# A change to a kernel

A Trainium2 kernel in raw Bass. Each change is traced through the code before it is run; then its result is given, and at the end why.

## The inputs

From the reference program:

~~~python
D_MODEL = 1024
BATCH = 1
SEQ = 1024
DEPTH = 1
DEC_BATCH = 8
DEC_SEQ = 8
PAST_LEN = 1024
PAGE_SIZE = 128
ATT_HEAD_DIM = 64
ATT_GROUPS = ((128, 1), (512, 4), (2048, 16))
N_ATT_GROUPS = 3
ATT_HEADS_PER_GROUP = 4
ATT_HEADS = N_ATT_GROUPS * ATT_HEADS_PER_GROUP
ATT_WIDTH = ATT_HEADS * ATT_HEAD_DIM
ATT_OUT_WIDTH = ATT_HEADS_PER_GROUP * ATT_HEAD_DIM
ATT_BLOCK = 128
ALIBI_MAX_EXP = 8.0
HG_HEADS = 4
HG_DK = 128
HG_DV = 128
HG_KW = HG_HEADS * HG_DK
HG_VW = HG_HEADS * HG_DV
HG_CHUNK = 64
PEER_HEADS = 8
PEER_NKEYS = 128
PEER_EXPERTS = PEER_NKEYS * PEER_NKEYS
PEER_DHALF = 128
PEER_DQ = 2 * PEER_DHALF
PEER_TOPK = 16
PEER_BLOCK = 256
N_MOD = 6
NORM_EPS = 1e-6
IN_SPLITS = (ATT_WIDTH, ATT_WIDTH, ATT_WIDTH, HG_KW, HG_VW, HG_KW, HG_VW, D_MODEL, D_MODEL)
IN_COLS = sum(IN_SPLITS)
kernel_name = "hybrid_dilated_attn_hgrn2_peer_adaln_step"
F32 = jnp.float32
_drawn_inputs = setup_inputs
def setup_inputs(seed: int = 0) -> dict:
    key = jax.random.key(seed)
    ks = jax.random.split(key, 32)
    def nrm(k, shape, scale):
        return jax.random.normal(k, shape, F32) * scale
    def buf_shape(window):
        return (DEPTH, DEC_BATCH, min(window, PAST_LEN), ATT_HEADS_PER_GROUP, ATT_HEAD_DIM)
    D = D_MODEL
    return {
        "x_prompt": nrm(ks[0], (BATCH, SEQ, D), 1.0),
        "x_sample": nrm(ks[1], (DEC_BATCH, DEC_SEQ, D), 1.0),
        "cache_k0": nrm(ks[2], buf_shape(ATT_GROUPS[0][0]), 1.0),
        "cache_v0": nrm(ks[3], buf_shape(ATT_GROUPS[0][0]), 1.0),
        "cache_k1": nrm(ks[4], buf_shape(ATT_GROUPS[1][0]), 1.0),
        "cache_v1": nrm(ks[5], buf_shape(ATT_GROUPS[1][0]), 1.0),
        "cache_k2": nrm(ks[6], buf_shape(ATT_GROUPS[2][0]), 1.0),
        "cache_v2": nrm(ks[7], buf_shape(ATT_GROUPS[2][0]), 1.0),
        "state_hgrn": nrm(ks[8], (DEPTH, DEC_BATCH, HG_HEADS, HG_DK, HG_DV), 0.3),
        "c_prompt": nrm(ks[9], (BATCH, D), 1.0),
        "c_sample": nrm(ks[10], (DEC_BATCH, D), 1.0),
        "ada_w": nrm(ks[11], (DEPTH, D, N_MOD * D), 0.5 * D ** -0.5),
        "ada_b": nrm(ks[12], (DEPTH, N_MOD * D), 0.02),
        "norm1_g": 1.0 + nrm(ks[13], (DEPTH, D), 0.02),
        "w_in": nrm(ks[14], (DEPTH, D, IN_COLS), D ** -0.5),
        "w_att_branch": nrm(ks[15], (DEPTH, ATT_OUT_WIDTH, D), ATT_OUT_WIDTH ** -0.5),
        "w_hg_branch": nrm(ks[16], (DEPTH, HG_VW, D), HG_VW ** -0.5),
        "w_out": nrm(ks[17], (DEPTH, D, D), D ** -0.5),
        "hg_lower_bound": nrm(ks[18], (DEPTH + 1, HG_KW), 0.1),
        "hg_norm_g": 1.0 + nrm(ks[19], (DEPTH, HG_DV), 0.02),
        "norm2_g": 1.0 + nrm(ks[20], (DEPTH, D), 0.02),
        "peer_wq": nrm(ks[21], (DEPTH, D, PEER_HEADS * PEER_DQ), D ** -0.5),
        "peer_subkeys": nrm(ks[22], (DEPTH, PEER_HEADS, 2, PEER_NKEYS, PEER_DHALF), PEER_DHALF ** -0.5),
        "peer_u": nrm(ks[23], (DEPTH, PEER_EXPERTS, D), D ** -0.5),
        "peer_v": nrm(ks[24], (DEPTH, PEER_EXPERTS, D), 0.5),
        "final_norm_g": 1.0 + nrm(ks[25], (D,), 0.02),
    }
def setup_inputs(seed=0):
    import zlib
    import numpy as np
    out = dict(_drawn_inputs(seed))
    spreads = {}
    factors = {'norm1_g': 2.856, 'hg_norm_g': 8.0, 'norm2_g': 17.681, 'final_norm_g': 7.749}
    for name, (base, spread) in spreads.items():
        noise = np.random.default_rng([zlib.crc32(name.encode()), seed]).standard_normal(out[name].shape)
        drawn = base * np.exp(spread * noise) if base else spread * noise
        out[name] = __import__('jax').numpy.asarray(drawn.astype(out[name].dtype))
    for name, factor in factors.items():
        out[name] = (out[name] * factor).astype(out[name].dtype)
    return out
~~~

## The kernel

This version passes the check below. Parts that the changes do not touch are left out, as marked.

~~~python
from contextlib import ExitStack
import numpy as np
import concourse.bass as bass
from concourse import mybir
F32 = mybir.dt.float32
F16 = mybir.dt.float16
U32 = mybir.dt.uint32
ALU = mybir.AluOpType
ACT = mybir.ActivationFunctionType
AX = mybir.AxisListType.X
P = 128
D = 1024
KD = D // P
SEQ = 1024
NB, NT = 8, 8
NS = NB * NT
# ... lines 17 to 21 left out
GW = HPG * DH
# ... lines 23 to 27 left out
HEADS, KEYS, TOPK, DHALF = 8, 128, 16, 128
# ... lines 29 to 96 left out
SCRATCH = {
    "mod": ([9, 6 * D], F32), "proj_n": ([TOK, NATC], F32), "proj_t": ([TRC, TOK], F32),
# ... lines 99 to 105 left out
        self.eng, self.sem, self.base, self.n = eng, sem, 0, 0
# ... lines 107 to 123 left out
    def sem(self, name):
        handle = self.nc.alloc_semaphore(name=name)
        self.sems.append(handle)
        return handle
# ... lines 128 to 140 left out
SPLIT = 64.0
def first_norm(pr, h_hi, h_lo, ct_hi, ct_lo):
    nc, t = pr.nc, pr.t
    CW, CHUNKS, RING, TILES, BANKS, TMP = 512, 4, 3, PT + 1, 5, 3
    UNITS = 2 * KD + 1
    (c_in, v_in, sig, silu, c_tr, ct, sq, ms, ln, rexp, newton, scaled, hi, lo, mod, biased, mstep, modulated, turned, tmp_done,
     hi_done, lo_done) = (pr.sem(f"fn_{n}") for n in (
         "c", "v", "sig", "silu", "ctr", "ct", "sq", "ms", "ln", "rexp", "newton", "scaled", "hi", "lo", "mod", "biased",
         "mstep", "modulated", "turned", "tmp", "hidone", "lodone"))
    x_in = [pr.sem(f"fn_xin{j}") for j in range(PT // 2 + 1)]
    w_in = [pr.sem(f"fn_win{c}") for c in range(CHUNKS)]
    w_v = t["ada_w"][0].rearrange("(k p) n -> p k n", p=P)
    with ExitStack() as cx:
# ... lines 154 to 156 left out
        w = [sb(f"w{s}", [P, KD, CW]) for s in range(RING)]
        w_hi, w_lo = ([sb(f"{n}{s}", [P, KD, CW], F16) for s in range(2)] for n in ("whi", "wlo"))
# ... lines 159 to 169 left out
        def _(sp):
            def load(c):
                sp.dma_start(w[c % RING][:, :, :], w_v[:, :, c * CW:(c + 1) * CW]).then_inc(w_in[c], 16)
# ... lines 173 to 184 left out
        def _(pool):
            pool.dma_start(rows[0:2 * KD, :], t["ada_b"][0, 0:2 * D].rearrange("(k p) -> k p", p=P)).then_inc(v_in, 16)
            pool.dma_start(rows[2 * KD:3 * KD, :], t["norm1_g"][0].rearrange("(k p) -> k p", p=P)).then_inc(v_in, 16)
        @block.tensor
        def _(pe):
            def modulations(c):
                for half in range(2):
# ... lines 192 to 198 left out
                    mm.then_inc(mod, 1)
# ... lines 200 to 224 left out
            for c in range(1, CHUNKS):
# ... lines 226 to 229 left out
        def _(act):
            def high(c):
                act.wait_ge(w_in[c], 16)
                for half in range(2):
                    a = slice(half * 256, half * 256 + 256)
                    if c >= 2:
                        act.wait_ge(mod, 2 * (c - 2) + half + 1)
                    nc.scalar.activation(w_hi[c % 2][:, :, a], w[c % RING][:, :, a], ACT.Copy, scale=SPLIT).then_inc(hi, 1)
# ... lines 238 to 241 left out
            high(0)
# ... lines 243 to 252 left out
            for c in range(1, CHUNKS):
                high(c)
            act.wait_ge(modulated, 2)
            for u in range(UNITS - 1):
# ... lines 257 to 259 left out
                nc.scalar.activation(tmp[u % TMP][:, :], p_t[u % BANKS][:, :], ACT.Identity, bias=shf[:, k, 0:1],
                                     scale=scl[:, k, 0:1]).then_inc(tmp_done, 1)
        @block.vector
        def _(dve):
            def low(c):
                for half in range(2):
                    a = slice(half * 256, half * 256 + 256)
                    dve.wait_ge(hi, 2 * c + half + 1)
                    nc.vector.scalar_tensor_tensor(w_lo[c % 2][:, :, a], w[c % RING][:, :, a], SPLIT, w_hi[c % 2][:, :, a],
                                                   ALU.mult, ALU.subtract).then_inc(lo, 1)
# ... lines 270 to 277 left out
            low(0)
# ... lines 279 to 291 left out
            for c in range(1, CHUNKS):
                low(c)
            over = lambda v: v.unsqueeze(2).broadcast_to([P, KD, 9])
            dve.wait_ge(biased, 2)
            dve.wait_ge(mod, 4)
            nc.vector.scalar_tensor_tensor(shf[:, :, :], p_m[0][:, :, :], 1.0 / SPLIT, over(vecs[:, 0:KD]), ALU.mult, ALU.add)\
                .then_inc(modulated, 1)
            dve.wait_ge(mod, 8)
            nc.vector.scalar_tensor_tensor(scl[:, :, :], p_m[1][:, :, :], 1.0 / SPLIT, over(vecs[:, KD:2 * KD]), ALU.mult, ALU.add)\
# ... lines 301 to 309 left out
            for u in range(UNITS - 1):
                cols = slice(u // KD * 512, u // KD * 512 + 512)
                parts(u, h_hi[:, u % KD, cols], h_lo[:, u % KD, cols], tmp[u % TMP][:, :])
            u = UNITS - 1
            by_seq = lambda v: v.rearrange("p (k b t) -> p k b t", k=KD, b=NB)
            mods = lambda v: v[:, :, 1:9].unsqueeze(3).broadcast_to([P, KD, NB, NT])
# ... lines 316 to 319 left out
            nc.vector.tensor_tensor(y, by_seq(p_t[u % BANKS][:, :]), mods(scl), ALU.mult).then_inc(mstep, 1)
            dve.wait_ge(mstep, 2)
            nc.vector.tensor_tensor(y, y, mods(shf), ALU.add).then_inc(tmp_done, 1)
# ... lines 323 to 325 left out
def load_modulation(pr, eng, buf, ix, landed):
    cols = slice(ix * D, (ix + 1) * D)
    eng.dma_start(buf[0][:, :], pr.t["mod"][0, cols].partition_broadcast(P)).then_inc(landed, 16)
    for b in range(NB):
        eng.dma_start(buf[1][b * NT:(b + 1) * NT, :], pr.t["mod"][1 + b, cols].partition_broadcast(NT)).then_inc(landed, 16)
def norm_modulate(pr, tag, prompt_src, sample_src, gain, scale_ix, shift_ix, h_hi, h_lo, ht=None):
    nc, t = pr.nc, pr.t
    TILES = PT + 1
# ... lines 334 to 337 left out
    with ExitStack() as cx:
# ... lines 339 to 353 left out
        def _(sp):
# ... lines 355 to 358 left out
            sp.dma_start(g_b[:, :], gain.partition_broadcast(P)).then_inc(mod_in, 16)
# ... lines 360 to 380 left out
        def _(dve):
# ... lines 382 to 401 left out
            def low_part(n, s, rows):
                dve.wait_ge(hi_done, n + 1)
                cols = bass.ds(n * P, rows)
                nc.vector.tensor_tensor(h_lo[:, :, cols], p_t[s][:, :, 0:rows], h_hi[:, :, cols], ALU.subtract).then_inc(lo_done, 1)
# ... lines 406 to 435 left out
def window_copies(pr):
# ... lines 437 to 439 left out
    for g, (w, _) in enumerate(GROUPS):
        for name, j in (("k", 1), ("v", 2)):
            cols = slice(natural(j, g), natural(j, g) + GW)
            dst, old = flat(t[f"{name}{g}_s"][0]), flat(t[f"cache_{name}{g}"][0])
            each = NB if w == P else 1
            copies += [(flat(t[f"{name}{g}_p"][0])[0], t["proj_n"][SEQ - w:SEQ, cols]),
                       (dst[:, w - NT:], t["proj_n"][SEQ:TOK, cols].rearrange("(b t) c -> b t c", t=NT))]
# ... lines 447 to 454 left out
def project_features(pr, tag, h_hi, h_lo, w_v, col0, cols, dst, row0, cw):
    nc = pr.nc
    ct, chunks = cw // P, cols // cw
    assert chunks % 2 == 0 and chunks * cw == cols
    w_in = [pr.sem(f"{tag}_win{s}") for s in range(2)]
    hi_done, lo_done, product, evacuated, stored, st_free = (pr.sem(f"{tag}_{n}") for n in (
        "hi", "lo", "product", "evac", "stored", "stfree"))
    with ExitStack() as cx:
        w = [cx.enter_context(nc.sbuf_tensor(f"{tag}_w{s}", [P, KD, cw], F32)) for s in range(2)]
        w_hi, w_lo = ([cx.enter_context(nc.sbuf_tensor(f"{tag}_{n}{s}", [P, KD, cw], F16)) for s in range(2)]
# ... lines 465 to 469 left out
        def _(sp):
            def load(c, s):
                sp.dma_start(w[s][:, :, :], w_v[:, :, bass.ds(c * cw + col0, cw)]).then_inc(w_in[s], 16)
# ... lines 473 to 494 left out
        def _(act):
            act.sem_inc(evacuated, 2)
            act.sem_inc(product, 2 * ct)
            def high(c, s):
                act.wait_ge(w_in[s], (c - s) * 8 + 16)
                act.wait_ge(product, (c + 1) * ct)
                nc.scalar.activation(w_hi[s][:, :, :], w[s][:, :, :], ACT.Copy, scale=SPLIT).then_inc(hi_done, 1)
            def step(c, s, more):
                if more:
                    high(c + 1, 1 - s)
                for j in range(ct):
# ... lines 506 to 508 left out
                    nc.scalar.activation(st[m][:, :], ps[m][:, 0:TOK], ACT.Copy, scale=1.0 / SPLIT).then_inc(evacuated, 1)
            high(0, 0)
            chunks_ahead(act, chunks, step)
        @block.vector
        def _(dve):
            def low(c, s):
                dve.wait_ge(hi_done, c + 1)
                nc.vector.scalar_tensor_tensor(w_lo[s][:, :, :], w[s][:, :, :], SPLIT, w_hi[s][:, :, :],
                                               ALU.mult, ALU.subtract).then_inc(lo_done, 1)
            with dve.Fori(0, chunks // 2) as i:
                for s in range(2):
                    low(i * 2 + s, s)
# ... lines 521 to 530 left out
NCOLS = (384,) * 6 + (512,) * 2
def natural(j, g):
    return (g * 3 + j) * GW
def project_attend(pr, h_hi, h_lo, w_v):
    nc, t = pr.nc, pr.t
    BLK, RING, BLOCKS = 8, 4, 24
    TILES = PT + 1
    CHUNKS, AHEAD_UNITS, EACH = len(NCOLS), 28, 2
    ALL_UNITS = CHUNKS * TILES
# ... lines 540 to 543 left out
    qkv_in = [pr.sem(f"pa_in{s}") for s in range(RING)]
    w_in, stored = ([pr.sem(f"pa_{n}{s}") for s in range(2)] for n in ("win", "stored"))
    src = t["proj_n"][0:SEQ, 0:3 * AW].rearrange("s (g j c) -> s j g c", j=3, g=3)
    first_col = lambda c: sum(NCOLS[:c])
    def rows_of(view, n):
        g, i, b = n // BLK, n % BLK // RING, n % RING
# ... lines 550 to 558 left out
    def landed(n):
        return sum(32 if x >= 2 * BLK else 16 for x in range(n % RING, n + 1, RING))
# ... lines 561 to 571 left out
    with ExitStack() as cx:
# ... lines 573 to 577 left out
        qkv = [sb(f"qkv{s}", [P, 3, GW]) for s in range(RING)]
        qk_t = [sb(f"qkt{s}", [P, 4, P]) for s in range(RING)]
# ... lines 580 to 593 left out
        def _(sp):
            def load_weights(c):
# ... lines 596 to 605 left out
                for at, a, e in parts:
                    sp.dma_start(w[s][:, :, at:at + e - a], w_v[:, :, a:e]).then_inc(w_in[s], 16)
            def store(c):
                s, a, cw = c % 2, first_col(c), NCOLS[c]
                sp.wait_ge(emptied, (c + 1) * TILES + 2)
                sp.dma_start(t["proj_n"][0:SEQ, a:a + cw].rearrange("(m p) c -> p m c", p=P),
                             st[s][:, 0:PT, 0:cw]).then_inc(stored[s], 16)
                sp.dma_start(t["proj_n"][SEQ:TOK, a:a + cw], st[s][0:NS, PT, 0:cw]).then_inc(stored[s], 16)
            def load(n):
                g, b = n // BLK, n % RING
# ... lines 616 to 624 left out
            store(0)
            store(1)
# ... lines 627 to 631 left out
            store(2)
            for n in range(BLOCKS):
                done = min(ALL_UNITS, AHEAD_UNITS + EACH * n) // TILES
                for c in range(min(ALL_UNITS, AHEAD_UNITS + EACH * (n - 1)) // TILES if n else 3, done):
                    store(c)
# ... lines 637 to 642 left out
            for s in range(2):
                sp.wait_ge(stored[s], CHUNKS // 2 * 32)
        @block.tensor
        def _(pe):
            def fill(u):
                c, m = u // TILES, u % TILES
                rows, cw, s = (P if m < PT else NS), NCOLS[c], c % 2
# ... lines 650 to 652 left out
                for k in range(KD):
                    for e, (h, x) in enumerate(((h_hi, w_hi), (h_hi, w_lo), (h_lo, w_hi))):
                        mm = nc.tensor.matmul(ps_f[u % 2][0:rows, 0:cw], h[:, k, m * P:m * P + rows], x[s][:, k, 0:cw],
                                              start=(k == 0 and e == 0), stop=(k == KD - 1 and e == 2))
                mm.then_inc(filled, 1)
            def turn(n):
                b = n % RING
# ... lines 660 to 665 left out
            def score(n):
                b = n % RING
                pe.wait_ge(qkt, n + 2)
                pe.wait_ge(t_done, n + 1)
                for h in range(HPG):
                    a, hp = 64 * (h % 2), h // 2
                    for kb in keys_of(n):
                        keys = qk_t[b if kb else (b - 1) % RING]
# ... lines 674 to 685 left out
            def values(n):
                b, s, kbs = n % RING, n % 2, keys_of(n)
                pe.wait_ge(pt_ready, n + 2)
                pe.wait_ge(o_done, n + 1)
                for h in range(HPG):
                    for kb in kbs:
                        v = qkv[b if kb else (b - 1) % RING][:, 2, h * DH:(h + 1) * DH]
# ... lines 693 to 717 left out
        def _(act):
            def high(c, half):
                s, cw, ks = c % 2, NCOLS[c], slice(half * 4, half * 4 + 4)
                if half == 0:
                    act.wait_ge(w_in[s], (c // 2 + 1) * 32)
                    if c >= 2:
                        act.wait_ge(filled, (c - 1) * TILES)
                nc.scalar.activation(w_hi[s][:, ks, 0:cw], w[s][:, ks, 0:cw], ACT.Copy, scale=SPLIT).then_inc(hi_done, 1)
            def empty(u):
                c, m = u // TILES, u % TILES
                rows, cw, s = (P if m < PT else NS), NCOLS[c], c % 2
# ... lines 729 to 731 left out
                nc.scalar.activation(st[s][0:rows, m, 0:cw], ps_f[u % 2][0:rows, 0:cw], ACT.Copy, scale=1.0 / SPLIT)\
                    .then_inc(emptied, 1)
            def turned(n):
                act.wait_ge(tr, n + 1)
                act.wait_ge(scored, n + 1)
                nc.scalar.copy(qk_t[n % RING][:, :, :], ps_tr[:, :, :]).then_inc(qkt, 1)
            def exps(n):
# ... lines 739 to 742 left out
                for h in range(HPG):
                    ex = nc.scalar.activation(pr_[s][:, h, k0:], sc[s][:, h, k0:], ACT.Exp, bias=nb[s][:, h:h + 1],
# ... lines 745 to 755 left out
            for c in range(2):
                for half in range(2):
                    high(c, half)
            for u in range(AHEAD_UNITS - 2):
                empty(u)
                if u % TILES == PT and u // TILES < 2:
                    for half in range(2):
                        high(u // TILES + 2, half)
# ... lines 764 to 766 left out
            for n in range(BLOCKS):
# ... lines 768 to 776 left out
                for half, c in enumerate(split_at(n)):
                    if c is not None:
                        high(c, half)
            outputs(BLOCKS - 1)
        @block.vector
        def _(dve):
            def low(c, half):
                s, cw, ks = c % 2, NCOLS[c], slice(half * 4, half * 4 + 4)
                dve.wait_ge(hi_done, 2 * c + half + 1)
                nc.vector.scalar_tensor_tensor(w_lo[s][:, ks, 0:cw], w[s][:, ks, 0:cw], SPLIT, w_hi[s][:, ks, 0:cw],
                                               ALU.mult, ALU.subtract).then_inc(lo_done, 1)
# ... lines 788 to 790 left out
                    pen = pr.c("pen0")[:, 0:2 * P]
                else:
                    pen = pr.c(f"pen{g}")[:, -2 * P:][:, k0:] if g < 2 else pr.c("pen2")
                dve.wait_ge(scored, n + 4)
                dve.wait_ge(exp_done, n + 1)
                for h in range(HPG):
                    last = nc.vector.scalar_tensor_tensor(sc[s][:, h, k0:], pen, 8.0 * SLOPES[4 * g + h],
                                                          ps_s[:, bank_of(h), k0:], ALU.mult, ALU.add)
                last.then_inc(t_done, 1)
                dve.wait_ge(t_done, n + 2)
                nc.vector.tensor_reduce(m8[s][:, :], sc[s][:, :, k0:], AX, ALU.max).then_inc(mstep, 1)
                dve.wait_ge(mstep, n + 1)
                nc.vector.tensor_scalar(nb[s][:, :], m8[s][:, :], -0.125, None, ALU.mult).then_inc(m_ready, 1)
            def probs(n):
                s = n % 2
                dve.wait_ge(p_turned, n + 3)
                dve.wait_ge(pv_done, n + 2)
                if has_prev(n):
                    cp = nc.vector.tensor_copy(p_t[s][:, :, :], ps_pt[:, :, :])
                else:
                    half = lambda x: x.rearrange("p (h k) q -> p h k q", k=2)[:, :, 1, :]
                    cp = nc.vector.tensor_copy(half(p_t[s][:, :, :]), half(ps_pt[:, :, :]))
                cp.then_inc(pt_ready, 1)
                dve.wait_ge(rec_free, n + 1)
                nc.vector.tensor_copy(rec[s][:, :, DH], m8[s][:, :])
                nc.vector.tensor_copy(rec[s][:, :, DH + 1], den[s][:, :]).then_inc(ml_done, 1)
            nc.vector.memset(qkv[RING - 1][:, :, :], 0.0).then_inc(zeroed, 1)
            nc.vector.memset(qk_t[RING - 1][:, :, :], 0.0).then_inc(zeroed, 1)
            dve.sem_inc(t_done, 1)
            dve.sem_inc(pt_ready, 1)
            dve.sem_inc(ml_done, 2)
            for c in range(4):
                for half in range(2):
                    low(c, half)
            for n in range(2):
                maxima(n)
            for n in range(BLOCKS):
                probs(n)
                if n + 2 < BLOCKS:
                    maxima(n + 2)
                for half, c in enumerate(split_at(n)):
                    if c is not None:
                        low(c, half)
        @block.gpsimd
        def _(pool):
            pool.sem_inc(rec_free, 2)
            for n in range(BLOCKS):
                g, s = n // BLK, n % 2
                pool.wait_ge(o_done, n + 2)
                pool.wait_ge(ml_done, n + 3)
                for a, e, rows in rows_of(t["att_rec"][g, 0:SEQ].rearrange("s (h c) -> s h c", h=HPG), n):
                    pool.dma_start(rows, rec[s][a:e, :, :]).then_inc(rec_stored, 16)
                pool.wait_ge(rec_stored, transfers(n) * 16)
                pool.sem_inc(rec_free, 1)
def mixer(pr):
    nc, t = pr.nc, pr.t
    w_v = t["w_in"][0].rearrange("(k p) n -> p k n", p=P)
    with nc.sbuf_tensor("h_hi1", [P, KD, TOK], F16) as h_hi, nc.sbuf_tensor("h_lo1", [P, KD, TOK], F16) as h_lo, \
            nc.sbuf_tensor("ct_hi", [P, KD, 9], F16) as ct_hi, nc.sbuf_tensor("ct_lo", [P, KD, 9], F16) as ct_lo:
        first_norm(pr, h_hi, h_lo, ct_hi, ct_lo)
        project_attend(pr, h_hi, h_lo, w_v)
        project_features(pr, "pt", h_hi, h_lo, w_v, C_ZQ, 2 * HW, t["proj_t"], 0, 2 * P)
        for stage in (attention_sample,):
            pr.clear_semaphores()
            stage(pr)
        pr.clear_semaphores()
        attention_merge(pr, ct_hi, ct_lo)
        pr.clear_semaphores()
        recurrence(pr, h_hi, h_lo, w_v)
def attention_merge(pr, ct_hi, ct_lo):
    nc, t = pr.nc, pr.t
    (top, diff, w_done, den, rden, wn, prod, att, turned, evac, stored, tfree) = (pr.sem(f"am_{n}") for n in (
        "top", "diff", "w", "den", "rden", "wn", "prod", "att", "turned", "evac", "stored", "tfree"))
    wl_done = pr.sem("am_wl")
# ... lines 865 to 870 stand in the diff
    cond_v = t["ada_w"][0].rearrange("(k p) n -> p k n", p=P)
    with ExitStack() as cx:
        sb = lambda name, shape: [cx.enter_context(nc.sbuf_tensor(f"am_{name}{s}", shape, F32)) for s in range(2)]
        rec = sb("rec", [P, 3, HPG, REC])
        mx, de, re = sb("mx", [P, HPG]), sb("de", [P, HPG]), sb("re", [P, HPG])
        w, wl = sb("w", [P, 3, HPG]), sb("wl", [P, 3, HPG])
# ... lines 877 to 883 stand in the diff
        src = t["att_rec"].rearrange("g t c -> t g c")
        sample = t["sample_rec"].rearrange("g (b h t) c -> g b h t c", h=HPG, t=NT)
        dst = t["att_t"].rearrange("(k p) t -> p k t", p=P)
        def tiles(eng, tile):
            for n in range(PT):
                tile(n, n % 2, n // 2, P)
            tile(PT, 0, PT // 2, NS)
        @block.sync
        def _(sp):
            def load_chunk(c):
                if c >= CHUNKS:
# ... lines 895 to 909 stand in the diff
                        .then_inc(rec_in[s], 16)
                    return
                for g in range(3):
                    for h in range(HPG):
                        sp.dma_start(rec[s][0:NS, g, h, :], sample[g, :, h]).then_inc(rec_in[s], 16)
            tiles(sp, load)
# ... lines 916 to 922 stand in the diff
                                                   ALU.mult, ALU.subtract).then_inc(a_lo, 1)
            def modulation(c):
# ... lines 925 to 931 stand in the diff
                m = rec[s][r, :, :, DH]
                over_g = lambda x: x.unsqueeze(1).broadcast_to([rows, 3, HPG])
                dve.wait_ge(rec_in[s], i * 16 + (16 if rows == P else 16 * 3 * HPG))
# ... lines 935 to 941 stand in the diff
                nc.vector.tensor_reduce(de[s][r, :], wl[s][r].rearrange("p g h -> p h g"), AX, ALU.add).then_inc(den, 1)
                dve.wait_ge(den, n + 1)
                nc.vector.reciprocal(re[s][r, :], de[s][r, :]).then_inc(rden, 1)
                dve.wait_ge(rden, n + 1)
                nc.vector.tensor_tensor(wl[s][r], w[s][r], over_g(re[s][r, :]), ALU.mult).then_inc(wn, 1)
                dve.wait_ge(wn, n + 1)
# ... lines 948 to 963 stand in the diff
                act.wait_ge(w_in[c % RING], (c // RING + 1) * 32)
                for half in range(2):
                    a = slice(half * 256, half * 256 + 256)
                    if c >= 2:
                        act.wait_ge(a_mod, c - 1)
                    nc.scalar.activation(cw_hi[c % 2][:, :, a], cw[c % RING][:, :, a], ACT.Copy, scale=SPLIT).then_inc(a_hi, 1)
# ... lines 970 to 994 stand in the diff
                for k in range(KD):
                    for e, (x, y) in enumerate(((ct_hi, cw_hi), (ct_hi, cw_lo), (ct_lo, cw_hi))):
                        mm = nc.tensor.matmul(ps_m[c % 2][:, :], x[:, k, :], y[c % 2][:, k, :],
                                              start=(k == 0 and e == 0), stop=(k == KD - 1 and e == 2))
                mm.then_inc(a_mod, 1)
            pe.sem_inc(turned, 2)
            tiles(pe, tile)
        @block.gpsimd
        def _(pool):
            def store(c):
# ... lines 1005 to 1018 stand in the diff
    nc, t = pr.nc, pr.t
    loaded, zeroed, new_tr, new_t, stored = (pr.sem(f"as_{n}") for n in ("loaded", "zeroed", "newtr", "newt", "stored"))
    (qbd_done, ktr, kt_done, scored, t_done, mstep, m_ready, exp_done, p_turned, pt_ready, pv_done, picked,
     rec_done, rec_free) = (pr.sem(f"as_{n}") for n in (
         "qbd", "ktr", "kt", "scored", "tdone", "mstep", "mready", "exp", "pturned", "ptready", "pv", "picked",
         "rec", "recfree"))
    kv_in = [pr.sem(f"as_in{g}") for g in range(3)]
    NKB = (1, 4, 4)
    penw = sum(W_S)
    with ExitStack() as cx:
        sb = lambda name, shape: cx.enter_context(nc.sbuf_tensor(f"as_{name}", shape, F32))
        ps = lambda name, shape: cx.enter_context(nc.psum_tensor(f"as_{name}", shape, F32))
        new = sb("new", [P, 3, 3, GW])
        new_tt = sb("newt", [P, 2, 3, 2, NS])
        kc = [sb(f"k{g}", [P, 4, NKB[g] * GW]) for g in range(3)]
        vc = [sb(f"v{g}", [P, 4, NKB[g] * GW]) for g in range(3)]
        qbd = [sb(f"qbd{g}", [P, 2, 4, HPG, NT]) for g in range(3)]
        k_t = [sb(f"kt{s}", [P, 2, 512]) for s in range(2)]
        sc, prob = sb("sc", [P, 576]), sb("prob", [P, 640])
        p_t = sb("pt", [P, 5, P])
        m8, nb, den = sb("m8", [P, 1]), sb("nb", [P, 1]), sb("den", [P, 1])
        pick, rec = sb("pick", [P, HPG, DH]), sb("rec", [P, REC])
        ps_k = ps("ps_k", [P, 2, 512])
        ps_s, ps_n = ps("ps_s", [P, 512]), ps("ps_n", [P, 512])
        ps_pt, ps_o = ps("ps_pt", [P, 5, P]), ps("ps_o", [P, GW])
        block = cx.enter_context(nc.Block("attention_sample"))
        @block.sync
        def _(sp):
            for g in range(3):
                sp.dma_start(new[0:NS, :, g, :], t["proj_n"][SEQ:TOK, g * 3 * GW:(g + 1) * 3 * GW]
                             .rearrange("s (j c) -> s j c", j=3)).then_inc(loaded, 16)
            with sp.Fori(0, 2) as i:
                for g in range(3):
                    sp.wait_ge(pv_done, i * 3 + g + 1)
                    for buf, name in ((kc, "k"), (vc, "v")):
                        src = t[f"cache_{name}{g}"][0].rearrange("b w h d -> b w (h d)")[bass.ds(i * 4, 4)]
                        if g == 0:
                            sp.dma_start(buf[g][:, :, :], src.rearrange("b p c -> p b c")).then_inc(kv_in[g], 16)
                        elif g == 1:
                            sp.dma_start(buf[g][:, :, :], src.rearrange("b (p k) c -> p b (k c)", p=P)).then_inc(kv_in[g], 16)
                        else:
                            v = src.rearrange("b (u r) c -> u b (r c)", r=16)
                            for e in range(2):
                                sp.dma_start(buf[g][64 * e:64 * e + 64, :, :],
                                             v[:, :, e * 4 * GW:(e + 1) * 4 * GW]).then_inc(kv_in[g], 16)
        @block.tensor
        def _(pe):
            pe.wait_ge(loaded, 48)
            for g in range(3):
                for j in range(4):
                    mm = nc.tensor.transpose(ps_k[:, 0, j * NS:(j + 1) * NS],
                                             new[0:NS, j // 2, g, (j % 2) * P:(j % 2 + 1) * P], pr.c("ident")[0:NS, 0:NS])
                mm.then_inc(new_tr, 1)
                pe.wait_ge(new_t, g + 1)
            pe.sem_inc(pv_done, 3)
            pe.sem_inc(scored, 2)
            with pe.Fori(0, 2) as i:
                for g in range(3):
                    n, nk, w = i * 3 + g, NKB[g], NKB[g] * P
                    pe.wait_ge(kv_in[g], i * (64 if g == 2 else 32) + (64 if g == 2 else 32))
                    pe.wait_ge(qbd_done, n + 1)
                    pe.wait_ge(t_done, n + 1)
                    for b in range(4):
                        q = n * 4 + b
                        pe.wait_ge(kt_done, q + 1)
                        for hp in range(2):
                            for kb in range(nk):
                                a = kb * GW + hp * P
                                mm = nc.tensor.transpose(ps_k[:, hp, kb * P:(kb + 1) * P], kc[g][:, b, a:a + P],
                                                         pr.c("ident"))
                        mm.then_inc(ktr, 1)
                        pe.wait_ge(kt_done, q + 2)
                        rows = slice(32 * b, 32 * b + 32)
# ... lines 1092 to 1112 left out
        def _(act):
            act.sem_inc(kt_done, 1)
            with act.Fori(0, 2) as i:
                for g in range(3):
# ... lines 1117 to 1123 left out
                    nc.scalar.activation(prob[:, 0:w + NS], sc[:, 0:w + NS], ACT.Exp, bias=nb[:, :], scale=0.125,
# ... lines 1125 to 1186 left out
def recurrence(pr, h_hi, h_lo, w_v):
# ... lines 1188 to 1197 left out
    w_in, z_stored = ([pr.sem(f"hg_{n}{s}") for s in range(2)] for n in ("win", "zstored"))
    w_hi_done, w_lo_done, filled, emptied = (pr.sem(f"hg_{n}") for n in ("whi", "wlo", "filled", "emptied"))
    ZC, UNITS = 2 * P, 5
    with ExitStack() as cx:
# ... lines 1202 to 1231 left out
        def _(sp):
            for r in range(2):
                sp.dma_start((lb, oml)[r][:, :], t["hg_lower_bound"][r].partition_broadcast(P)).then_inc(base_in, 16)
# ... lines 1235 to 1239 left out
            def load_weights(c, s):
                sp.dma_start(w[s][:, :, :], w_v[:, :, C_ZA + c * ZC:C_ZA + (c + 1) * ZC]).then_inc(w_in[s], 16)
# ... lines 1242 to 1275 left out
        def _(act):
# ... lines 1277 to 1290 left out
            def high(c):
                act.wait_ge(w_in[c % 2], c // 2 * 16 + 16)
                if c >= 2:
                    act.wait_ge(filled, (c - 1) * UNITS)
                nc.scalar.activation(w_hi[c % 2][:, :, :], w[c % 2][:, :, :], ACT.Copy, scale=SPLIT).then_inc(w_hi_done, 1)
            def empty(c, u):
# ... lines 1297 to 1300 left out
                if u == 1:
                    nc.scalar.activation(z[c % 2][0][:, SEQ:TOK], bank[:, 0:NS], ACT.Copy, scale=1.0 / SPLIT)
# ... lines 1303 to 1306 left out
                nc.scalar.activation(out, src, ACT.Copy, scale=1.0 / SPLIT).then_inc(emptied, 1)
            def tile(n, s, rows, ch, kind):
# ... lines 1309 to 1320 left out
                if kind == "p":
# ... lines 1322 to 1324 left out
                    if n + 1 < PT:
                        high(n + 1)
# ... lines 1327 to 1338 left out
            high(0)
# ... lines 1340 to 1368 left out
        def _(dve):
# ... lines 1370 to 1389 left out
            def low(c):
                dve.wait_ge(w_hi_done, c + 1)
                nc.vector.scalar_tensor_tensor(w_lo[c % 2][:, :, :], w[c % 2][:, :, :], SPLIT, w_hi[c % 2][:, :, :],
                                               ALU.mult, ALU.subtract).then_inc(w_lo_done, 1)
            def tile(n, s, rows, ch, kind):
# ... lines 1395 to 1445 left out
                if n + 1 < PT:
                    low(n + 1)
# ... lines 1448 to 1453 left out
            low(0)
            tiles(tile, 0)
        @block.tensor
        def _(pe):
            def fill(c, u, ks):
# ... lines 1459 to 1465 left out
                for j, a, width, at in spans:
                    cols = slice(j * P, (j + 1) * P)
                    for k in ks:
                        for e, (y, x) in enumerate(((w_hi, h_hi), (w_hi, h_lo), (w_lo, h_hi))):
                            mm = nc.tensor.matmul(bank[:, at:at + width], y[c % 2][:, k, cols], x[:, k, a:a + width],
# ... lines 1471 to 1528 left out
def mixer_merge(pr):
# ... lines 1530 to 1533 left out
    w_in = [pr.sem(f"mm_win{s}") for s in range(2)]
# ... lines 1535 to 1537 left out
    with ExitStack() as cx:
# ... lines 1539 to 1553 left out
        def _(sp):
# ... lines 1555 to 1557 left out
            def load(c, s):
                sp.dma_start(w[s][:, 0:KA, :], wa_v[:, :, bass.ds(c * P, P)]).then_inc(w_in[s], 16)
                sp.dma_start(w[s][:, KA:, :], wh_v[:, :, bass.ds(c * P, P)]).then_inc(w_in[s], 16)
# ... lines 1561 to 1583 left out
        def _(act):
# ... lines 1585 to 1588 left out
            with act.Fori(0, turns) as i:
                for s in range(2):
                    act.wait_ge(w_in[s], i * 32 + 32)
                    act.wait_ge(prod_h, i * 2 + s + 1)
                    nc.scalar.activation(w_hi[s][:, :, :], w[s][:, :, :], ACT.Copy, scale=SPLIT).then_inc(w_hi_done, 1)
# ... lines 1594 to 1596 left out
        def _(dve):
# ... lines 1598 to 1602 left out
            def low(n, s):
                dve.wait_ge(w_hi_done, n + 1)
                nc.vector.scalar_tensor_tensor(w_lo[s][:, :, :], w[s][:, :, :], SPLIT, w_hi[s][:, :, :],
                                               ALU.mult, ALU.subtract).then_inc(w_lo_done, 1)
            def merge(n, s, another):
                if another:
                    low(n + 1, 1 - s)
                dve.wait_ge(sig, n + 1)
                dve.wait_ge(m_free, n + 1)
                for j, (ps, done, scaled) in enumerate(((ps_a, prod_a, scaled_a), (ps_h, prod_h, scaled_h))):
                    dve.wait_ge(done, n + (3 if j else 1))
                    nc.vector.scalar_tensor_tensor(ma[s][:, j, :], ps[:, 0:TOK], 1.0 / SPLIT, z[s][:, j, :],
# ... lines 1615 to 1618 left out
            low(0, 0)
# ... lines 1620 to 1630 left out
def mixer_output(pr):
# ... lines 1632 to 1635 left out
    w_in = [pr.sem(f"mo_win{k}") for k in range(KD)]
    in_ = [pr.sem(f"mo_in{s}") for s in range(2)]
    with ExitStack() as cx:
# ... lines 1639 to 1659 left out
        def _(sp):
            def constant_loads():
                for k in range(KD):
                    sp.dma_start(w[:, k, :], t["w_out"][0, k * P:(k + 1) * P, :]).then_inc(w_in[k], 16)
# ... lines 1664 to 1685 left out
        def _(act):
            def high_weights():
                for k in range(KD):
                    act.wait_ge(w_in[k], 16)
                    nc.scalar.activation(w_hi[:, k, :], w[:, k, :], ACT.Copy, scale=SPLIT).then_inc(w_hi_done, 1)
# ... lines 1691 to 1697 left out
        def _(dve):
            dve.sem_inc(gated, 2)
            dve.sem_inc(added, 2)
            def low(n, s, rows):
                dve.wait_ge(m_hi_done, n + 1)
                nc.vector.tensor_tensor(m_lo[s][:, :, 0:rows], mix[s][:, :, 0:rows], m_hi[s][:, :, 0:rows], ALU.subtract)\
                    .then_inc(m_lo_done, 1)
            def tile(n, s, i, rows):
                r = slice(0, rows)
                if rows == P:
                    low(n + 1, 1 - s, NS if isinstance(n, int) and n == PT - 1 else P)
                dve.wait_ge(product, n + 3)
                dve.wait_ge(o_free, n + 1)
                nc.vector.scalar_tensor_tensor(o[s][r, :], ps[s][r, :], 1.0 / SPLIT, g1[0 if rows == P else 1][r, :],
# ... lines 1712 to 1714 left out
            low(0, 0, P)
            for k in range(KD):
                dve.wait_ge(w_hi_done, k + 1)
                nc.vector.scalar_tensor_tensor(w_lo[:, k, :], w[:, k, :], SPLIT, w_hi[:, k, :], ALU.mult, ALU.subtract)\
# ... lines 1719 to 1735 left out
def score_weights(pr, wsc_hi, wsc_lo):
# ... lines 1737 to 1741 left out
    w_in = [pr.sem(f"sw_in{s}") for s in range(2)]
    with ExitStack() as cx:
# ... lines 1744 to 1755 left out
        def _(sp):
            sp.dma_start(sub[:, :, :], t["peer_subkeys"][0].rearrange("h p k d -> k (h p) d")).then_inc(sub_in, 16)
            load = lambda k, s: sp.dma_start(raw[s][:, :, :].rearrange("p j f -> p (j f)"), wq[k]).then_inc(w_in[s], 16)
# ... lines 1759 to 1764 left out
        def _(pe):
# ... lines 1766 to 1787 left out
            with pe.Fori(0, KD // 2) as i:
                for s in range(2):
                    k = i * 2 + s
                    pe.wait_ge(w_in[s], i * 16 + 16)
# ... lines 1792 to 1808 left out
        def _(dve):
            with dve.Fori(0, KD) as k:
                for q in range(NQ):
                    dve.wait_ge(product, k * NQ + q + 3)
                    nc.vector.tensor_scalar(part(wsc_hi, k, q), ps_o[q % 2][:, :], SPLIT, None, ALU.mult).then_inc(hi_done, 1)
                    dve.wait_ge(hi_done, k * NQ + q + 1)
                    nc.vector.scalar_tensor_tensor(part(wsc_lo, k, q), ps_o[q % 2][:, :], SPLIT, part(wsc_hi, k, q),
                                                   ALU.mult, ALU.subtract).then_inc(lo_done, 1)
def key_scores(pr, h_hi, h_lo, wsc_hi, wsc_lo):
# ... lines 1818 to 1820 left out
    with ExitStack() as cx:
# ... lines 1822 to 1837 left out
        def _(act):
            for n in range(PT + 1):
# ... lines 1840 to 1843 left out
                nc.scalar.activation(st[s][0:rows, :], ps[s][0:rows, :], ACT.Copy, scale=1.0 / SPLIT).then_inc(evacuated, 1)
# ... lines 1845 to 1853 left out
EB = 4
SLOTS, PER_SLOT = PT + 2, 8
AHEAD = SLOTS * PER_SLOT
# ... lines 1857 to 1860 left out
def experts(pr, h_hi, h_lo, finish):
    nc, t = pr.nc, pr.t
    HP = 2 * HEADS
    NGR, FIRST = KEYS // EB, AHEAD // EB
# ... lines 1865 to 1886 left out
    with ExitStack() as cx:
# ... lines 1888 to 1910 left out
        with ExitStack() as late:
# ... lines 1912 to 1924 left out
            def run(eng, half):
                half(0, None, 0)
                half(1, 0, 1)
                with eng.Fori(1, FIRST // 2) as i:
                    half(i * 2, i * 2 - 1, 0, True)
                    half(i * 2 + 1, i * 2, 1, True)
                with eng.Fori(FIRST // 2, NGR // 2 - 1) as i:
# ... lines 1932 to 1936 left out
            def is_kept(g1, kept):
                return kept or (isinstance(g1, int) and g1 < FIRST)
# ... lines 1939 to 2000 left out
            def _(pool):
                pool.sem_inc(v_lo_done, 2)
                def half(g1, g2, p, kept=False):
                    if g1 is None:
                        return
                    for b in range(EB):
# ... lines 2007 to 2009 left out
                        nc.gpsimd.tensor_scalar(v[s][:, :], v[s][:, :], SPLIT, None, ALU.mult).then_inc(v_sc, 1)
# ... lines 2011 to 2020 left out
            def _(act):
                act.sem_inc(gelu_done, 1)
                def split(eb, s):
# ... lines 2024 to 2026 left out
                    nc.scalar.activation(u_hi[s][:, :, :], u[s][:, :].rearrange("p (k d) -> p k d", k=KD), ACT.Copy, scale=SPLIT)\
                        .then_inc(u_hi_done, 1)
                def gelu(eb, s):
                    act.wait_ge(acted, eb + 3)
                    nc.scalar.activation(wa[s][:, :], ps_a[:, 0:TOK], ACT.Gelu_apprx_tanh, scale=1.0 / SPLIT).then_inc(gelu_done, 1)
# ... lines 2032 to 2084 left out
            def _(dve):
# ... lines 2086 to 2096 left out
                def split(eb, s):
                    dve.wait_ge(u_hi_done, eb + 1)
                    V.scalar_tensor_tensor(u_lo[s][:, :, :].rearrange("p k d -> p (k d)"), u[s][:, :], SPLIT,
# ... lines 2100 to 2312 left out
def output_norm(pr, acc):
# ... lines 2314 to 2318 left out
    with ExitStack() as cx:
# ... lines 2320 to 2335 left out
        def _(sp):
            load_modulation(pr, sp, g2, 5, base_in)
            sp.dma_start(fg[:, :], t["final_norm_g"].partition_broadcast(P)).then_inc(base_in, 16)
# ... lines 2339 to 2350 left out
        def _(dve):
# ... lines 2352 to 2354 left out
            def residual(n, s, i, rows):
# ... lines 2356 to 2362 left out
                V.scalar_tensor_tensor(y[s][r, :], part, 1.0 / (SPLIT * WSCALE), g2[0 if rows == P else 1][r, :],
# ... lines 2364 to 2420 left out
        pr = Program(nc, t, ctx, scratch_kind)
# ... lines 2422 to 2426 left out
_INS = ["x_prompt", "x_sample", "cache_k0", "cache_v0", "cache_k1", "cache_v1", "cache_k2", "cache_v2", "state_hgrn",
        "c_prompt", "c_sample", "ada_w", "ada_b", "norm1_g", "w_in", "w_att_branch", "w_hg_branch", "w_out",
# ... lines 2429 to 2450 left out
~~~

## The check

Each version is built for the chip and then run in the instruction-level simulator with its race detector on. The run must end, and the outputs must be finite and agree with the reference within bounds. A version can fail by a data race, a semaphore race, a deadlock, NaN or inf, wrong values, a read of memory that it has not written, or a refusal by the build. The simulator fills memory that was never written with NaN and refuses most reads of bytes that still belong to an earlier tile. The race detector takes semaphore waits and drains, with what follows from them, as order. Queue order serves between TensorE's matmuls and transposes, except in the row-tile case below; on another engine it does not order a compute instruction's write after an earlier compute instruction's read, whatever the distance. It also counts as data races, when nothing orders them, two engines on one PSUM bank and 32-partition quadrant, reads included; two matmuls from different row tiles of one tiling mode into one bank and quadrant; and two Pool instructions in which different Q7 cores both read or both write the same 16 partitions, the cores being counted from each operand's start partition. A wait on an engine's compute instruction covers its earlier compute instructions. Most reads of SBUF or PSUM bytes last written under another tensor's name are refused, padding included.

## Change 1, to the kernel above

~~~diff
--- before.py
+++ after.py
@@ -865,6 +865,7 @@
     rec_in = [pr.sem(f"am_in{s}") for s in range(2)]
     w_in = [pr.sem(f"ad_in{s}") for s in range(3)]
     a_hi, a_lo, a_mod, a_sum = (pr.sem(f"ad_{n}") for n in ("hi", "lo", "mod", "sum"))
+    b_in = pr.sem("ad_bias")
     a_stored = [pr.sem(f"ad_stored{s}") for s in range(2)]
     CW, FIRST, RING = 512, 2 * D, 3
     CHUNKS = (6 * D - FIRST) // CW
@@ -877,7 +878,7 @@
         o3, at, at_t = sb("o3", [P, 3, HPG, DH]), sb("at", [P, GW]), sb("att", [P, 2, P])
         ps = [cx.enter_context(nc.psum_tensor(f"am_ps{s}", [P, 2, P], F32)) for s in range(2)]
         ad = lambda name, shape, n, dt=F32: [cx.enter_context(nc.sbuf_tensor(f"ad_{name}{s}", shape, dt)) for s in range(n)]
-        cw, bias, mods = ad("w", [P, KD, CW], RING), ad("b", [9, CW], RING), ad("mod", [9, CW], 2)
+        cw, bias, mods = ad("w", [P, KD, CW], RING), ad("b", [9, CHUNKS * CW], 1)[0], ad("mod", [9, CW], 2)
         cw_hi, cw_lo = ad("whi", [P, KD, CW], 2, F16), ad("wlo", [P, KD, CW], 2, F16)
         ps_m = [cx.enter_context(nc.psum_tensor(f"ad_ps{s}", [9, CW], F32)) for s in range(2)]
         block = cx.enter_context(nc.Block("attention_merge"))
@@ -895,15 +896,16 @@
                     return
                 if c >= RING:
                     sp.wait_ge(a_lo, 2 * (c - RING) + 2)
-                    sp.wait_ge(a_sum, c - RING + 3)
                 cols = slice(FIRST + c * CW, FIRST + (c + 1) * CW)
                 sp.dma_start(cw[c % RING][:, :, :], cond_v[:, :, cols]).then_inc(w_in[c % RING], 16)
-                sp.dma_start(bias[c % RING][:, :], t["ada_b"][0, cols].partition_broadcast(9)).then_inc(w_in[c % RING], 16)
-            for c in range(RING):
-                load_chunk(c)
+            load_chunk(0)
+            sp.dma_start(bias[:, :], t["ada_b"][0, FIRST:].partition_broadcast(9)).then_inc(b_in, 16)
             def load(n, s, i, rows):
-                if n >= 2:
-                    load_chunk(n - 2 + RING)
+                if n == 2:
+                    load_chunk(1)
+                    load_chunk(2)
+                if n >= 3:
+                    load_chunk(n)
                 sp.wait_ge(prod, n + 1)
                 if rows == P:
                     sp.dma_start(rec[s][:, :, :, :].rearrange("p g h c -> p g (h c)"), src[bass.ds(n * P, P)])\
@@ -916,7 +918,7 @@
         @block.vector
         def _(dve):
             def low(c, half):
-                if c < CHUNKS:
+                if 0 <= c < CHUNKS:
                     a = slice(half * 256, half * 256 + 256)
                     dve.wait_ge(a_hi, 2 * c + half + 1)
                     nc.vector.scalar_tensor_tensor(cw_lo[c % 2][:, :, a], cw[c % RING][:, :, a], SPLIT, cw_hi[c % 2][:, :, a],
@@ -925,7 +927,7 @@
                 dve.wait_ge(a_mod, c + 1)
                 if c >= 2:
                     dve.wait_ge(a_stored[c % 2], c // 2 * 16)
-                nc.vector.scalar_tensor_tensor(mods[c % 2][:, :], ps_m[c % 2][:, :], 1.0 / SPLIT, bias[c % RING][:, :],
+                nc.vector.scalar_tensor_tensor(mods[c % 2][:, :], ps_m[c % 2][:, :], 1.0 / SPLIT, bias[:, c * CW:(c + 1) * CW],
                                                ALU.mult, ALU.add).then_inc(a_sum, 1)
             def tile(n, s, i, rows):
                 r = slice(0, rows)
@@ -935,7 +937,7 @@
                 nc.vector.tensor_reduce(mx[s][r, :], m.rearrange("p g h -> p h g"), AX, ALU.max).then_inc(top, 1)
                 dve.wait_ge(top, n + 1)
                 nc.vector.tensor_tensor(w[s][r], m, over_g(mx[s][r, :]), ALU.subtract).then_inc(diff, 1)
-                low(n, 0)
+                low(n - 1, 0)
                 dve.wait_ge(w_done, n + 1)
                 nc.vector.tensor_tensor(wl[s][r], w[s][r], rec[s][r, :, :, DH + 1], ALU.mult).then_inc(wl_done, 1)
                 dve.wait_ge(wl_done, n + 1)
@@ -948,16 +950,19 @@
                 nc.vector.tensor_tensor(o3[s][r], rec[s][r, :, :, 0:DH],
                                         wl[s][r].unsqueeze(3).broadcast_to([rows, 3, HPG, DH]), ALU.mult)\
                     .then_inc(prod, 1)
-                low(n, 1)
-                if n:
-                    modulation(n - 1)
+                low(n - 1, 1)
+                if n >= 3:
+                    modulation(n - 3)
                 dve.wait_ge(prod, n + 3)
                 dve.wait_ge(turned, n + 1)
                 nc.vector.tensor_reduce(at[s][r, :], o3[s][r].rearrange("p g h c -> p (h c) g"), AX, ALU.add)\
                     .then_inc(att, 1)
             dve.sem_inc(prod, 2)
             dve.sem_inc(a_sum, 2)
+            dve.wait_ge(b_in, 16)
             tiles(dve, tile)
+            for c in range(CHUNKS - 2, CHUNKS):
+                modulation(c)
         @block.scalar
         def _(act):
             def high(c):
@@ -970,25 +975,24 @@
             def tile(n, s, i, rows):
                 act.wait_ge(diff, n + 1)
                 nc.scalar.activation(w[s][0:rows], w[s][0:rows], ACT.Exp, scale=0.125).then_inc(w_done, 1)
-                if n + 1 < CHUNKS:
-                    high(n + 1)
+                if n < CHUNKS:
+                    high(n)
                 act.wait_ge(turned, n + 3)
                 act.wait_ge(tfree, n + 1)
                 nc.scalar.copy(at_t[s][:, :, 0:rows], ps[s][:, :, 0:rows]).then_inc(evac, 1)
             act.sem_inc(evac, 2)
-            high(0)
             tiles(act, tile)
         @block.tensor
         def _(pe):
             def tile(n, s, i, rows):
+                if n:
+                    chunk(n - 1)
                 pe.wait_ge(att, n + 1)
                 pe.wait_ge(evac, n + 1)
                 for k in range(2):
                     tr = nc.tensor.transpose(ps[s][:, k, 0:rows], at[s][0:rows, k * P:(k + 1) * P],
                                              pr.c("ident")[0:rows, 0:rows])
                 tr.then_inc(turned, 1)
-                if n < CHUNKS:
-                    chunk(n)
             def chunk(c):
                 pe.wait_ge(a_lo, 2 * c + 2)
                 pe.wait_ge(a_sum, c + 1)
@@ -1005,14 +1009,16 @@
                 pool.wait_ge(a_sum, c + 3)
                 pool.dma_start(t["mod"][:, FIRST + c * CW:FIRST + (c + 1) * CW], mods[c % 2][:, :]).then_inc(a_stored[c % 2], 16)
             def tile(n, s, i, rows):
-                if n:
-                    store(n - 1)
+                if n >= 3:
+                    store(n - 3)
                 pool.wait_ge(evac, n + 3)
                 pool.dma_start(dst[:, :, bass.ds(n * P, rows)], at_t[s][:, :, 0:rows]).then_inc(stored, 16)
                 pool.wait_ge(stored, n * 16 + 16)
                 pool.sem_inc(tfree, 1)
             pool.sem_inc(tfree, 2)
             tiles(pool, tile)
+            for c in range(CHUNKS - 2, CHUNKS):
+                store(c)
             for s in range(2):
                 pool.wait_ge(a_stored[s], CHUNKS // 2 * 16)
 def attention_sample(pr):
~~~

### Trace

1. Hunks in order, without judgement.
 - New semaphore `b_in`.
 - `bias` goes from three `[9, 512]` buffers to one `[9, CHUNKS * CW]`.
 - SP: `load_chunk` loses the `a_sum` wait and the bias DMA. Only chunk 0 is loaded up front, then one bias DMA on `b_in`. Chunks 1 and 2 load at n=2, and chunk n at n>=3.
 - DVE: `low` gets a lower bound, and `modulation` reads a column slice of `bias`.
 - DVE: tile calls `low(n - 1, ...)`.
 - DVE: `modulation(n - 3)` for n>=3, a `b_in` wait, and a tail loop.
 - ACT: `high(n)` inside tile n replaces `high(0)` up front plus `high(n + 1)`.
 - PE: `chunk(n - 1)` comes before the tile's transposes.
 - Pool: `store(n - 3)` and a tail loop.

2. Sizes. `FIRST` = 2048 and `CW` = 512, so `CHUNKS` = (6144 - 2048) / 512 = 8. `tiles` runs n = 0..8. `bias` is 4096 * 4 = 16384 bytes per partition, against 3 * 2048 = 6144 before, a growth of 10 KiB. Does it still fit? The large buffers here are `cw` 48 KiB, `cw_hi` and `cw_lo` 32 KiB, `bias` 16 KiB, `mods` 4 KiB, `o3` 6 KiB, `rec` roughly 6 KiB, and `at` and `at_t` 4 KiB, about 117 KiB. `project_attend` runs under the same `h_hi`/`h_lo` and holds `w` 32, the halves 32, `qkv` 12 and `qk_t` 8 KiB, plus a two-buffer `st` indexed over nine tiles of up to 512 columns, about 36 KiB. That is already about 120 KiB before its other buffers, so space raises no objection.

3. Bias operand. `t["ada_b"][0, FIRST:]` has 6144 - 2048 = 4096 elements, broadcast to 9 rows, matching `bias[:, :]`. The slice for c=7 is columns 3584..4096, in bounds. DVE executes `dve.wait_ge(b_in, 16)` before any tile, and the one DMA gives the full 16. Every read of `bias` follows on DVE. With one buffer never rewritten, the removed `a_sum` wait protected only the old ring slot of `bias`; `cw` reuse is held by `sp.wait_ge(a_lo, 2 * (c - RING) + 2)`. That closes the bias itself.

4. What counted the removed bias DMA? It used to add 16 to `w_in[c % RING]`, next to the 16 of the weight DMA, so each chunk gave 32. The consumer is in `high`: `act.wait_ge(w_in[c % RING], (c // RING + 1) * 32)`. The hunk before that line ends ahead of it, and the next begins at old line 970, after `.then_inc(a_hi, 1)`. The wait is unchanged and still asks for 32 per chunk.

5. New totals. `w_in[0]` gets 16 from chunk 0, 16 from chunk 3 and 16 from chunk 6. `high(0)` needs 32, so it needs chunk 3 landed as well. Does anything else raise it? All of `attention_merge`'s increment lines are printed: the `sem_inc` calls name `prod`, `a_sum`, `evac`, `turned` and `tfree`, and the bias DMA now raises `b_in`. Nothing else touches `w_in`.

6. Can chunk 3 arrive before `high(0)` passes? Run by hand.
 - SP: `load_chunk(0)` gives `w_in[0]` = 16, and the bias follows. n=0 needs `prod` >= 1 and n=1 needs `prod` >= 2, both met by the initial 2. n=2 loads chunks 1 and 2 (`w_in[1]` = `w_in[2]` = 16), then waits for `prod` >= 3. n=3 calls `load_chunk(3)`, which waits for `a_lo` >= 2.
 - ACT: tile 0 waits for `diff` >= 1, does the Exp, increments `w_done`, then `high(0)` waits for `w_in[0]` >= 32 with the value at 16.
 - DVE: tile 0 calls `low(-1, 0)`, which the new bound skips. It gets `w_done` = 1, finishes the product (`prod` = 3), skips `low(-1, 1)` and makes `att` = 1. Tile 1 reaches `diff` = 2, then `low(0, 0)` waits for `a_hi` >= 1.
 - PE: tile 0 transposes. Tile 1 begins with `chunk(0)`, which waits for `a_lo` >= 2.
 - Pool: tile 0 waits for `evac` >= 3. That needs ACT's copy, which stands behind `high(0)`.

7. The circle: `high(0)` needs chunk 3's DMA; chunk 3 needs `a_lo` >= 2; `a_lo` comes only from `low(0, ...)`; that needs `a_hi`, which comes only from `high(0)`. No schedule opens it, since DMA timing changes only when the 16 arrives, not the total. In the previous version the two DMAs of chunk 0 made 32 and `high(0)` passed.

8. Would the reordering close without this? `chunk(c)` waits for `a_sum` >= c + 1. In tile n=8, DVE runs `low(7, ...)` and `modulation(5)`, and PE's `chunk(7)` needs `a_sum` >= 8, that is 2 + 6 sums, given by `modulation(5)`. `modulation(5)` needs `a_mod` >= 6 from `chunk(5)` in PE tile 6, which is earlier. From c=2, `modulation` needs `a_stored` of chunk c-2; `modulation(2)` in tile 5 needs `store(0)` from Pool tile 3. The tails give 6 and 7 on both engines, so each `a_stored` reaches 64. These orders hold and add no second cycle.

9. Does an earlier failure intervene? No unordered access is found before the stop: chunk 1 and 2 loads go to fresh `cw` slots, and the `bias` read is never reached. Operand shapes and engines are otherwise as before, so no build rule is met except possibly a deadlock finding, which is the same class.

10. Weighing: the stale multiplier 32 against 16 per chunk is a certain stall at the first `high(0)` on every schedule, ahead of any value being stored by this stage's modulation path. The forecast is a hang.

Verdict before the run: it deadlocks (chance of passing: 2 in 100).

### Result

The version deadlocked.

~~~text
DeadlockException: Deadlock detected!
simulate(): machine quiescent with 14 timeline(s) still parked — deadlock:
  Core 0: ACT waits for SP, SP waits for DVE, DVE waits for ACT.
  The program has branches, so an instruction said to be still to come may never run.
  Core 0: ACT is stuck at I-6135 (Activation, kernel.py:974): ad_in0 (Sem115) is 16 and must be >= 32. SP I-5885 (DMACopy, kernel.py:900) would add 16, but SP is stuck at it; 1 more instruction would add to it.
  Core 0: SP is stuck at I-5885 (DMACopy, kernel.py:900): ad_lo (Sem119) is 0 and must be >= 2. DVE I-5944 (
~~~

## Trying a fix

Steps 4 to 7 already found this fault. The stuck Activation is `high(0)`: `ad_in0` is 16 and must be >= 32. SP's I-5885 would add the next 16, but waits for `ad_lo` >= 2. The message is cut in DVE's entry.

~~~diff
--- before.py
+++ after.py
@@ -967,5 +967,5 @@
         def _(act):
             def high(c):
-                act.wait_ge(w_in[c % RING], (c // RING + 1) * 32)
+                act.wait_ge(w_in[c % RING], (c // RING + 1) * 16)
                 for half in range(2):
                     a = slice(half * 256, half * 256 + 256)
~~~

Each use of a `cw` slot now adds 16, and `high` asks for exactly that count. Chunk 3 is loaded only after `a_lo` >= 2, hence after `high(0)` has passed its wait, so `ad_in0` is not raced. The new risk is a fault in the moved chunks that the stall hid. The waits on `a_mod`, `a_sum`, `a_stored` and `turned` close by recount without a cycle, and the build accepted the larger `bias`, so a pass is likely. Chance of passing: 93 in 100.

The patched version passed the check.

The pass confirms that 16 per chunk is the count the wait needs, and that the moved loads, chunks and stores run to the end with right values in the simulator; the patched version was not run on a chip. The patch cures the fault and gives up no part of the change.

## Why change 1 failed

A wait for at least a count must ask for no more than the increments that can arrive before it without its own passing. That follows from the code. Before the change, the weight DMA and the bias DMA of each chunk together gave the 32 per round that `high` asks for; with one DMA per chunk and ring slot, a round gives 16.

The Trainium skill's page on debugging hangs names unsatisfiable semaphore waits as a cause of kernel hangs, so a chip would hang too (not run).

The trace in hindsight. The forecast was right, by the real cause. Steps 4 and 5 decided it, by setting the unchanged 32 against one increment of 16; steps 6 and 7 closed the circle that the message names. Recounted: 8 chunks, 16384 bytes of bias against 6144, `w_in[0]` raised by chunks 0, 3 and 6, `a_stored` at 64 each. The space estimate in step 2 rested partly on left-out lines; the pass of the patched version settles that doubt, and with it step 8's claim that the reordering adds no second cycle. The trace named no second fault.

To carry over. When a DMA is moved off a semaphore that it shared with another DMA, recount the increments per round and compare them with the multiplier in every wait on that semaphore, including waits outside the diff.
